# A change to a kernel

A Trainium2 kernel in raw Bass. Each change is traced through the code before it is run; then its result is given, and at the end why.

## The inputs

From the reference program:

~~~python
D_MODEL = 1024
BATCH = 1
SEQ = 256
DEPTH = 1
RET_HEADS = 4
RET_QK_DIM = 64
RET_V_DIM = 128
RET_CHUNK = 128
RET_WIDTH = RET_HEADS * RET_V_DIM
MOBA_HEADS = 8
MOBA_HEAD_DIM = 64
MOBA_WIDTH = MOBA_HEADS * MOBA_HEAD_DIM
MOBA_BLOCK = 256
MOBA_TOPK = 3
MOBA_QBLOCK = 64
REL_BUCKETS = 32
REL_MAX_DIST = 128
D_FF = -(-8 * D_MODEL // (3 * 256)) * 256
MIX_WIDTH = RET_WIDTH + MOBA_WIDTH
IN_COLS = 2 * RET_HEADS * RET_QK_DIM + 2 * RET_WIDTH + 3 * MOBA_WIDTH
EPS = 1e-6
ROPE_BASE = 10000.0
kernel_name = "hybrid_retention_moba_sandwich_block"
_drawn_inputs = setup_inputs
def setup_inputs(seed: int = 0) -> dict:
    key = jax.random.key(seed)
    ks = jax.random.split(key, 12)
    f32 = jnp.float32
    def w(k, shape, fan_in):
        return jax.random.normal(k, shape, f32) * fan_in ** -0.5
    def gain(k):
        return 1.0 + 0.02 * jax.random.normal(k, (DEPTH, D_MODEL), f32)
    return {
        "x": jax.random.normal(ks[0], (BATCH, SEQ, D_MODEL), f32),
        "w_in": w(ks[1], (DEPTH, D_MODEL, IN_COLS), D_MODEL),
        "w_out": w(ks[2], (DEPTH, MIX_WIDTH, D_MODEL), MIX_WIDTH),
        "pre_mix_norm": gain(ks[3]),
        "post_mix_norm": gain(ks[4]),
        "pre_ffn_norm": gain(ks[5]),
        "post_ffn_norm": gain(ks[6]),
        "rel_bias": 0.5 * jax.random.normal(ks[7], (REL_BUCKETS, MOBA_HEADS), f32),
        "w_gate": w(ks[8], (DEPTH, D_MODEL, D_FF), D_MODEL),
        "w_up": w(ks[9], (DEPTH, D_MODEL, D_FF), D_MODEL),
        "w_down": w(ks[10], (DEPTH, D_FF, D_MODEL), D_FF),
    }
def setup_inputs(seed=0):
    import zlib
    import numpy as np
    out = dict(_drawn_inputs(seed))
    spreads = {}
    factors = {'post_mix_norm': 3.484, 'pre_ffn_norm': 3.235, 'post_ffn_norm': 4.753}
    for name, (base, spread) in spreads.items():
        noise = np.random.default_rng([zlib.crc32(name.encode()), seed]).standard_normal(out[name].shape)
        drawn = base * np.exp(spread * noise) if base else spread * noise
        out[name] = __import__('jax').numpy.asarray(drawn.astype(out[name].dtype))
    for name, factor in factors.items():
        out[name] = (out[name] * factor).astype(out[name].dtype)
    return out
~~~

## The kernel

This version passes the check below. Parts that the changes do not touch are left out, as marked.

~~~python
import math
from contextlib import ExitStack
import numpy as np
import concourse.bass as bass
from concourse import mybir
F32 = mybir.dt.float32
F32R = mybir.dt.float32r
ALU = mybir.AluOpType
ACT = mybir.ActivationFunctionType
AX_X = mybir.AxisListType.X
P = 128
D = 1024
S = 256
NT = S // P
NK = D // P
RH, RD, RV = 4, 64, 128
MH, MD = 8, 64
MB = MH * MD // P
IN_COLS = 2 * RH * RD + 2 * RH * RV + 3 * MH * MD
DFF = -(-8 * D // (3 * 256)) * 256
EPS = 1e-6
BUCKETS, MAX_DIST = 32, 128
CW = 512
UNIT = 1024
RQK_COL, RV_COL, RG_COL, MQ_COL, MK_COL, MV_COL = range(6)
ORDER = [MQ_COL, MK_COL, MV_COL, RQK_COL, RV_COL, RG_COL]
NG = IN_COLS // CW
UPG = NK * CW // UNIT
KPU = UNIT // CW
N_IN = NG * UPG
WOUT_K = [4, 5, 6, 7, 0, 1, 2, 3]
N_OUT = len(WOUT_K)
FG = 256
NF = DFF // FG
GU = NK * 2 * FG // UNIT
DN = FG * D // (P * UNIT)
PER = GU + DN
RAW = 6
RING = 8
DRING = 4
HALVED = 3
LEAD = 5
LO_UNITS = {16: [], 17: [21], 18: [22], 19: [23, 24]}
MASKED = 1e30
REV = 2 * P + S // 2
Q_T, K_T, S0, RQK_T = 6, 9, 10, 18
PT_LAG, PV_LAG = 2, 3
RS_SLOT = {19: [0], 20: [1, 2], 21: [3]}
RS_BANK = [0, 0, 1, 0]
RPV_SLOT = {21: [0, 1], 22: [2, 3]}
MIX_T = 22
def backwards(ap):
    *outer, (step, n) = [list(d) for d in ap.ap]
    return bass.AP(ap.tensor, ap.offset + (n - 1) * step, [*outer, [-step, n]])
def hybrid_layer(nc, xt, x, g_in, g_post_mix, g_pre_ffn, g_post_ffn, rel_bias,
                 w_in, w_out, w_gu, w_dn, ident_c, rope_c, decay_c, bucket_c, bias_row, out):
    with ExitStack() as ctx:
        def sb(name, shape, dt=F32, scope=ctx):
            return scope.enter_context(nc.sbuf_tensor(name, shape, dt))
        def sem(name):
            return ctx.enter_context(nc.semaphore(name))
        raw = sb("raw", [P, RAW, UNIT])
        w_hi = sb("w_hi", [P, RING, UNIT], F32R)
        w_lo = sb("w_lo", [P, RING, UNIT], F32R)
        a_hi = sb("a_hi", [P, NK, S], F32R)
        a_lo = sb("a_lo", [P, NK, S], F32R)
        m_hi = sb("m_hi", [P, NK, S], F32R)
        m_lo = sb("m_lo", [P, NK, S], F32R)
        xs = sb("xs", [P, NT, D])
        xg = sb("xg", [P, NT, D])
        gm = sb("gm", [P, D])
        gp = sb("gp", [P, D])
        gf = sb("gf", [P, D])
        junk = sb("junk", [P, CW])
        ident = sb("ident", [P, P])
        gin = sb("gin", [P, NK])
        ms = sb("ms", [P, 4, NT, 2])
        va = sb("va", [P, 4, NT])
        rstd = sb("rstd", [P, 4, NT])
        nq = sb("nq", [P, NT])
        half = sb("half", [P, RH])
        warm = sb("warm", [P, RH])
        X_, MIX_, X1_, F_ = range(4)
        RET_ = 4
        FACTORS = [(what, t) for what in (X_, RET_, MIX_, X1_, F_) for t in range(NT)]
        with ExitStack() as attn:
            v = sb("v", [P, NT, CW], scope=attn)
            rv = sb("rv", [P, NT, CW], scope=attn)
            decay = sb("decay", [P, RH, 3 * P], scope=attn)
            rope = sb("rope", [P, NT, 3, RD // 2], scope=attn)
            lmin = sb("lmin", [P, NT, MH], scope=attn)
            esum = sb("esum", [P, NT, MH], scope=attn)
            erec = sb("erec", [P, NT, MH], scope=attn)
            rms4 = sb("rms4", [P, NT, RH], scope=attn)
            rs4 = sb("rs4", [P, NT, RH], scope=attn)
            with ExitStack() as early:
                xT = sb("xT", [P, NK, S], scope=early)
                qn = sb("qn", [P, NT, CW], scope=early)
                kn = sb("kn", [P, NT, CW], scope=early)
                rel = sb("rel", [BUCKETS + 1, MH], scope=early)
                bucket = sb("bucket", [BUCKETS + 1, REV], scope=early)
                brow = sb("brow", [MH, REV], scope=early)
            with ExitStack() as late:
                rot = sb("rot", [P, NT, CW], scope=late)
                rot_b = sb("rot_b", [P, CW], scope=late)
                rT = sb("rT", [P, 4, S], scope=late)
                rs = sb("rs", [P, RH, 3 * P], scope=late)
                with ExitStack() as mid:
                    bias = sb("bias", [P, MH, S], scope=mid)
                    qT = sb("qT", [P, MB, S], scope=mid)
                    kT = sb("kT", [P, MB, S], scope=mid)
                    pr = sb("pr", [P, 3, 3 * P], scope=mid)
# ... lines 113 to 125 left out
        bank01 = ctx.enter_context(nc.psum_tensor("bank01", [P, 2, CW], F32))
        bank23 = ctx.enter_context(nc.psum_tensor("bank23", [P, 2, CW], F32))
        bank45 = ctx.enter_context(nc.psum_tensor("bank45", [P, 2, CW], F32))
        bank67 = ctx.enter_context(nc.psum_tensor("bank67", [P, 2, CW], F32))
        pj = [bank01, bank23]
# ... lines 131 to 137 left out
        pf = [bank67, bank23]
        raw_half = [sem(f"raw_half{i}") for i in range(HALVED)]
        raw_loaded = [sem(f"raw_loaded{i}") for i in range(RAW)]
        warmed = sem("warmed")
        hi_half = sem("hi_half")
        lo_half = sem("lo_half")
        hi_ready = sem("hi_ready")
        lo_ready = sem("lo_ready")
        w_used = sem("w_used")
        d_used = sem("d_used")
        xt_loaded = [sem(f"xt_loaded{i}") for i in range(NK // KPU)]
        xt_first = sem("xt_first")
        gin_loaded = sem("gin_loaded")
        x_loaded = [sem(f"x_loaded{t}") for t in range(NT)]
        gm_loaded = sem("gm_loaded")
        gp_loaded = sem("gp_loaded")
        gf_loaded = sem("gf_loaded")
        ident_loaded = sem("ident_loaded")
        rope_loaded = sem("rope_loaded")
        decay_loaded = sem("decay_loaded")
        rel_loaded = sem("rel_loaded")
        rel_one = sem("rel_one")
        brow_done = sem("brow_done")
        brow_ready = sem("brow_ready")
        brow_stored = sem("brow_stored")
        bias_loaded = sem("bias_loaded")
        x_hi = sem("x_hi")
        x_lo = sem("x_lo")
        sq_done = sem("sq_done")
# ... lines 167 to 173 left out
        k_nat = sem("k_nat")
# ... lines 175 to 214 left out
        dn_done = sem("dn_done")
        f_done = sem("f_done")
        res_part = sem("res_part")
        res_ready = sem("res_ready")
        out_stored = sem("out_stored")
        def gu_n(g, s):
            return N_IN + N_OUT + GU + PER * (g - 1) + s
        def dn_n(g, j):
            if isinstance(g, int) and g == NF - 1:
                return N_IN + N_OUT + GU + PER * g + j
            return N_IN + N_OUT + GU + PER * g + GU + j
        assert PER == RAW
        def wait_raw(eng, n, rounds=0):
            eng.wait_ge(raw_loaded[n % RAW], 16 * rounds + 16 * (n // RAW + 1))
        def wait_factor(eng, what, t):
            eng.wait_ge(rstd_ready, FACTORS.index((what, t)) + 1)
        def wait_projection(eng, group, t):
            if t == 0:
                eng.wait_ge(proj_done, group + 1)
            else:
                eng.wait_ge(w_used, UPG * (group + 1))
        def wait_mixer(eng, t, c):
            if (t, c) == (1, 1):
                eng.wait_ge(w_used, N_IN + N_OUT)
            else:
                eng.wait_ge(wm_done, 2 * t + c + 1)
        def wait_gate_up(eng, g, t):
            if t == 0:
                eng.wait_ge(gu_done, g + 1)
            else:
                eng.wait_ge(w_used, GU * g + (N_IN + N_OUT + GU))
        def wait_down(eng, g, t):
            if t == 0:
                eng.wait_ge(dn_done, g + 1)
            else:
                eng.wait_ge(d_used, DN * g + DN)
        block = ctx.enter_context(nc.Block())
        @block.sync
        def _(sp):
            def load(n, slot, src):
                if not (isinstance(n, int) and n < RAW):
                    sp.wait_ge(lo_ready, n - RAW + 1)
                sp.dma_start(raw[:, slot, :], src).then_inc(raw_loaded[slot], 16)
            for n in range(N_IN):
                if n == 0:
                    sp.dma_start(xT[:, 0:1, :], xt[:, 0:1, :]).then_inc(xt_first, 16)
                elif n < NK // KPU:
                    sp.dma_start(xT[:, KPU * n:KPU * (n + 1), :], xt[:, KPU * n:KPU * (n + 1), :]
                                 ).then_inc(xt_loaded[n], 16)
                if 4 <= n < 4 + NT:
                    sp.dma_start(xs[:, n - 4, :], x[(n - 4) * P:(n - 3) * P, :]).then_inc(x_loaded[n - 4], 16)
                if n == 6:
                    sp.dma_start(ident[:, :], ident_c).then_inc(ident_loaded, 16)
                if n < HALVED:
                    for i in range(KPU):
                        sp.dma_start(raw[:, n, i * CW:(i + 1) * CW], w_in[n][:, i * CW:(i + 1) * CW]
                                     ).then_inc(raw_half[n] if i == 0 else raw_loaded[n], 16)
                        if (n, i) == (0, 0):
                            sp.dma_start(xT[:, 1:KPU, :], xt[:, 1:KPU, :]).then_inc(xt_loaded[0], 16)
                else:
                    load(n, n % RAW, w_in[n])
                if n == 10:
                    sp.dma_start(rope[:, :, :, :], rope_c).then_inc(rope_loaded, 16)
                if n == 12:
                    sp.dma_start(decay[:, :, :], decay_c).then_inc(decay_loaded, 16)
                if n == 14:
                    sp.dma_start(gp[:, :], g_pre_ffn.broadcast_to([P, D])).then_inc(gp_loaded, 16)
                if n == 16:
                    sp.dma_start(gm[:, :], g_post_mix.broadcast_to([P, D])).then_inc(gm_loaded, 16)
                if n == 18:
                    sp.dma_start(gf[:, :], g_post_ffn.broadcast_to([P, D])).then_inc(gf_loaded, 16)
            for i in range(N_OUT):
                load(N_IN + i, (N_IN + i) % RAW, w_out[i])
            base = N_IN + N_OUT
            for s in range(GU):
                load(base + s, (base + s) % RAW, w_gu[s])
            def group(g, n0):
                for s in range(GU):
                    load(gu_n(g, s), (n0 + s) % RAW, w_gu[GU * g + s])
                for j in range(DN):
                    load(dn_n(g - 1, j), (n0 + GU + j) % RAW, w_dn[DN * (g - 1) + j])
# ... lines 296 to 302 left out
            for t in range(NT):
                for c in range(2):
                    sp.wait_ge(res_ready, 2 * t + c + 1)
                    sp.dma_start(out[t * P:(t + 1) * P, c * CW:(c + 1) * CW],
                                 res[:, t, c * CW:(c + 1) * CW]).then_inc(out_stored, 16)
            sp.wait_ge(out_stored, 16 * 2 * NT)
        @block.gpsimd
        def _(pool):
            def factor(i):
                what, t = FACTORS[i]
                src = rms4[:, t, :] if what == RET_ else va[:, what, t:t + 1]
                dst = rs4[:, t, :] if what == RET_ else rstd[:, what, t:t + 1]
                pool.wait_ge(var_ready, i + 1)
                pool.tensor_tensor(dst, src, half[:, 0:src.shape[1]], ALU.pow).then_inc(rstd_ready, 1)
# ... lines 317 to 319 left out
            pool.wait_ge(half_ready, 1)
            pool.dma_start(rel[0:BUCKETS, :], rel_bias).then_inc(rel_loaded, 16)
            pool.dma_start(bucket[:, :], bucket_c).then_inc(rel_loaded, 16)
            for i in range(NT):
# ... lines 324 to 331 left out
            for t in range(NT):
                pool.wait_ge(x_loaded[t], 16)
                pool.tensor_tensor(xg[:, t, :], xs[:, t, :], gp[:, :], ALU.mult).then_inc(xg_ready, 1)
            pool.wait_ge(xg_ready, NT)
            pool.tensor_tensor(gp[:, :], gm[:, :], gp[:, :], ALU.mult).then_inc(xg_ready, 1)
            for what in (RET_, MIX_):
                for t in range(NT):
# ... lines 339 to 349 left out
        def _(act):
            def hi_in(n):
                wait_raw(act, n)
                if n >= RING:
                    act.wait_ge(w_used, n - RING + 1)
                act.activation(w_hi[:, n % RING, :], raw[:, n % RAW, :], ACT.Copy).then_inc(hi_ready, 1)
            squared = [0]
            def squares(what, t, c, src):
                if squared[0]:
                    act.wait_ge(sq_done, squared[0])
                squared[0] += 1
                act.activation(junk[:, 0:CW], src, ACT.Square, scale=1.0 / math.sqrt(D),
                               accum_out=ms[:, what, t, c:c + 1]).then_inc(sq_done, 1)
            act.dma_start(gin[:, :], g_in).then_inc(gin_loaded, 16)
            act.wait_ge(half_ready, 1)
            act.activation(warm[:, :], half[:, :], ACT.Copy).then_inc(warmed, 1)
            act.wait_ge(gin_loaded, 16)
            act.wait_ge(xt_first, 16)
            for i in range(NK // KPU):
                for k in range(KPU * i, KPU * (i + 1)):
                    if k == 1 or (k > 1 and k % KPU == 0):
                        act.wait_ge(xt_loaded[i], 16)
                    act.activation(a_hi[:, k, :], xT[:, k, :], ACT.Copy, scale=gin[:, k:k + 1]
                                   ).then_inc(x_hi, 1)
                    if i < HALVED:
                        cols = slice(k % KPU * CW, (k % KPU + 1) * CW)
                        if k % KPU == 0:
                            act.wait_ge(raw_half[i], 16)
                        else:
                            wait_raw(act, i)
                        act.activation(w_hi[:, i, cols], raw[:, i, cols], ACT.Copy
                                       ).then_inc(hi_half if k % KPU == 0 else hi_ready, 1)
                if i >= HALVED:
                    hi_in(i)
            hi_in(4)
            for t in range(NT):
                act.wait_ge(x_loaded[t], 16)
                for c in range(2):
                    squares(X_, t, c, xs[:, t, c * CW:(c + 1) * CW])
            act.wait_ge(brow_done, 1)
            act.activation(brow[:, :], wk[0:MH, 0, 0:REV], ACT.Copy).then_inc(brow_ready, 1)
            def rows_out(dst, group, scale, done):
                for t in range(NT):
                    wait_projection(act, group, t)
                    act.activation(dst[:, t, :], pj[group % 2][:, t, :], ACT.Copy,
                                   scale=scale(t)).then_inc(done, 1)
            def turned_out(dst, src, turned, done, order=lambda ap: ap):
                for t in range(NT):
                    act.wait_ge(turned, t + 1)
                    act.activation(dst[:, :, t * P:(t + 1) * P],
                                   order(src[:, t, :].rearrange("p (b i) -> p b i", i=P)), ACT.Copy
                                   ).then_inc(done, 1)
            def r_x(t):
                return rstd[:, X_, t:t + 1]
# ... lines 404 to 438 left out
            for t in range(NT):
                wait_projection(act, NG - 1, t)
                act.activation(gate[:, t, :], pj[1][:, t, :], ACT.Silu, scale=r_x(t)).then_inc(gate_ready, 1)
            for n in range(N_IN + LEAD, N_IN + N_OUT):
                hi_in(n)
# ... lines 444 to 450 left out
            def mixer_squares(t, c):
                wait_mixer(act, t, c)
                squares(MIX_, t, c, pm[t][:, c, :])
            def a_hi_part(t, c):
                act.wait_ge(hg_turned, 2 * t + c + 1)
                act.activation(a_hi[:, 4 * c:4 * c + 4, t * P:(t + 1) * P],
                               ph[:, c, :].rearrange("p (b i) -> p b i", i=P), ACT.Copy
                               ).then_inc(ahi_ready, 1)
            def x1_squares(t):
                for c in range(2):
                    act.wait_ge(x1_ready, 2 * t + c + 1)
                    squares(X1_, t, c, xs[:, t, c * CW:(c + 1) * CW])
# ... lines 463 to 468 left out
            def hi_gu(g, s, g0):
                n0 = gu_n(g0, s)
                wait_raw(act, n0, g - g0)
                a0 = N_IN + N_OUT + GU * g0 + s
                act.wait_ge(w_used, N_IN + N_OUT + GU * g + s - RING + 1)
                act.activation(w_hi[:, a0 % RING, :], raw[:, n0 % RAW, :], ACT.Copy).then_inc(hi_ready, 1)
            def hi_dn(g, j, g0):
                n0 = dn_n(g0, j)
                wait_raw(act, n0, g - g0)
                if not (isinstance(g, int) and DN * g + j < DRING):
                    act.wait_ge(d_used, DN * g + j - DRING + 1)
                act.activation(d_hi[:, (DN * g0 + j) % DRING, :], raw[:, n0 % RAW, :], ACT.Copy
                               ).then_inc(hi_ready, 1)
            def silu(g, t):
                wait_gate_up(act, g, t)
                if not (isinstance(g, int) and g == 0):
                    act.wait_ge(hid_ready[t], g)
                act.activation(sil[:, t, :], pg[:, t, 0:FG], ACT.Silu, scale=rstd[:, X1_, t:t + 1]
                               ).then_inc(sil_ready[t], 1)
            def h_hi_part(g, t):
                act.wait_ge(h_turned[t], g + 1)
                if not (isinstance(g, int) and g == 0):
                    wait_down(act, g - 1, t)
                act.activation(h_hi[:, t, :, :], pt[:, t, 0:FG].rearrange("p (b i) -> p b i", i=P),
                               ACT.Copy).then_inc(hhi_ready[t], 1)
            def group(g, g0, more=True):
                if more:
                    for s in range(GU - 1):
                        hi_gu(g + 1, s, g0 + 1)
                silu(g, 0)
                h_hi_part(g - 1, 1)
                if more:
                    hi_gu(g + 1, GU - 1, g0 + 1)
                for j in range(DN):
                    hi_dn(g, j, g0)
                silu(g, 1)
                h_hi_part(g, 0)
# ... lines 506 to 510 left out
            hi_gu(1, 2, 1)
            wait_factor(act, X1_, 0)
            silu(0, 0)
            hi_gu(1, 3, 1)
            x1_squares(1)
            hi_dn(0, 0, 0)
            wait_factor(act, X1_, 1)
            silu(0, 1)
            h_hi_part(0, 0)
# ... lines 520 to 531 left out
        def _(dve):
            steps = [0]
            def small(ins):
                steps[0] += 1
                ins.then_inc(stat, 1)
                dve.wait_ge(stat, steps[0])
            def lo_in(n):
                dve.wait_ge(hi_ready, n + 1)
                dve.tensor_tensor(w_lo[:, n % RING, :], raw[:, n % RAW, :],
                                  w_hi[:, n % RING, :].bitcast(F32), ALU.subtract).then_inc(lo_ready, 1)
            def factor(what, t, squared):
                dve.wait_ge(sq_done, squared)
                dve.tensor_scalar(va[:, what, t:t + 1], ms[:, what, t, 0:1], ms[:, what, t, 1:2], EPS,
                                  ALU.add, ALU.add).then_inc(var_ready, 1)
            dve.wait_ge(gin_loaded, 16)
            dve.wait_ge(xt_first, 16)
            for i in range(NK // KPU):
                for k in range(KPU * i, KPU * (i + 1)):
                    if k == 1 or (k > 1 and k % KPU == 0):
                        dve.wait_ge(xt_loaded[i], 16)
                    dve.wait_ge(x_hi, k + 1)
                    dve.scalar_tensor_tensor(out=a_lo[:, k, :], in0=xT[:, k, :], scalar=gin[:, k:k + 1],
                                             in1=a_hi[:, k, :].bitcast(F32), op0=ALU.mult,
                                             op1=ALU.subtract).then_inc(x_lo, 1)
                    if i < HALVED:
                        cols = slice(k % KPU * CW, (k % KPU + 1) * CW)
                        dve.wait_ge(hi_half if k % KPU == 0 else hi_ready, i + 1)
                        dve.tensor_tensor(w_lo[:, i, cols], raw[:, i, cols], w_hi[:, i, cols].bitcast(F32),
                                          ALU.subtract).then_inc(lo_half if k % KPU == 0 else lo_ready, 1)
                if i >= HALVED:
                    lo_in(i)
            lo_in(4)
            for t in range(NT):
                factor(X_, t, 2 * t + 2)
            wait_factor(dve, X_, NT - 1)
            dve.tensor_scalar(nq[:, :], rstd[:, X_, :], -1.0 / math.sqrt(MD), None, ALU.mult
                              ).then_inc(nq_ready, 1)
            def rotary(t):
                half = RD // 2
                r = rstd[:, X_, t:t + 1]
                src = pj[1][:, t, :].rearrange("p (n d) -> p n d", d=half)
                halves = pj[1][:, t, :].rearrange("p (n a d) -> p n a d", a=2, d=half)
                turned = rot_b[:, :].rearrange("p (n a d) -> p n a d", a=2, d=half)
                def table(i, n):
                    return rope[:, t, i:i + 1, :].broadcast_to([P, n, half])
# ... lines 577 to 585 left out
            def logits(h):
                dve.wait_ge(s_done, h + 1)
                if h >= 3:
                    dve.wait_ge(pt_done, h - 2)
                for t, (a, b) in enumerate([(0, P), (P, 3 * P)]):
                    ins = dve.tensor_tensor_reduce(out=pr[:, h % 3, a:b], in0=wk[:, 0, a:b],
                                                   in1=bias[:, h, P - t * P:S], scale=1.0,
                                                   scalar=3.0e38, op0=ALU.add, op1=ALU.min,
                                                   accum_out=lmin[:, t, h:h + 1])
                ins.then_inc(l_ready, 1)
            for u in range(N_IN):
                if 0 <= u - (S0 + 1) < MH:
# ... lines 598 to 620 left out
                if u == S0 + PV_LAG + MH:
# ... lines 622 to 624 left out
                    for t in range(NT):
                        dve.tensor_tensor(mix[:, t, CW:D].rearrange("p (h e) -> p h e", e=MD),
                                          po[:, t, :].rearrange("p (h e) -> p h e", e=MD),
                                          erec[:, t, :].unsqueeze(2).broadcast_to([P, MH, MD]),
                                          ALU.mult).then_inc(mix_ready, 1)
                if u > S0 + PT_LAG + MH:
                    lo_in(u + LEAD)
                if u == MIX_T + 1:
# ... lines 633 to 645 left out
                    for t in range(NT):
                        wait_factor(dve, RET_, t)
                        dve.tensor_tensor(ret[:, t, :].rearrange("p (h e) -> p h e", e=RV),
                                          ro[:, t, :].rearrange("p (h e) -> p h e", e=RV),
                                          rs4[:, t, :].unsqueeze(2).broadcast_to([P, RH, RV]),
                                          ALU.mult).then_inc(ret_ready, 1)
            for t in range(NT):
                dve.wait_ge(gate_ready, t + 1)
# ... lines 654 to 666 left out
            def scaled(t):
# ... lines 668 to 683 left out
                for c in range(2):
                    cols = slice(c * CW, (c + 1) * CW)
                    dve.scalar_tensor_tensor(out=xg[:, t, cols], in0=mix[:, t, cols],
                                             scalar=rstd[:, MIX_, t:t + 1], in1=xg[:, t, cols],
                                             op0=ALU.mult, op1=ALU.add).then_inc(hg_ready, 1)
            def a_lo_part(t, c):
                dve.wait_ge(ahi_ready, 2 * t + c + 1)
                dve.tensor_tensor(a_lo[:, 4 * c:4 * c + 4, t * P:(t + 1) * P],
                                  ph[:, c, :].rearrange("p (b i) -> p b i", i=P),
                                  a_hi[:, 4 * c:4 * c + 4, t * P:(t + 1) * P].bitcast(F32), ALU.subtract
                                  ).then_inc(alo_ready, 1)
            def residual(t):
                for c in range(2):
                    cols = slice(c * CW, (c + 1) * CW)
                    dve.scalar_tensor_tensor(out=mix[:, t, cols], in0=pm[t][:, c, :],
                                             scalar=rstd[:, MIX_, t:t + 1], in1=gm[:, cols],
                                             op0=ALU.mult, op1=ALU.mult).then_inc(mixn_ready, 1)
            dve.wait_ge(gm_loaded, 16)
            scaled(0)
            scaled(1)
            def lo_gu(g, s, g0):
                n0 = gu_n(g0, s)
                slot = (N_IN + N_OUT + GU * g0 + s) % RING
                dve.wait_ge(hi_ready, gu_n(g, s) + 1)
                dve.tensor_tensor(w_lo[:, slot, :], raw[:, n0 % RAW, :], w_hi[:, slot, :].bitcast(F32),
                                  ALU.subtract).then_inc(lo_ready, 1)
            def lo_dn(g, j, g0):
                n0 = dn_n(g0, j)
                slot = (DN * g0 + j) % DRING
                dve.wait_ge(hi_ready, dn_n(g, j) + 1)
                dve.tensor_tensor(d_lo[:, slot, :], raw[:, n0 % RAW, :], d_hi[:, slot, :].bitcast(F32),
                                  ALU.subtract).then_inc(lo_ready, 1)
            def hidden(g, t):
                dve.wait_ge(sil_ready[t], g + 1)
                if not (isinstance(g, int) and g == 0):
                    dve.wait_ge(h_turned[t], g)
                dve.scalar_tensor_tensor(out=hid[:, t, :], in0=pg[:, t, FG:2 * FG],
                                         scalar=rstd[:, X1_, t:t + 1], in1=sil[:, t, :],
                                         op0=ALU.mult, op1=ALU.mult).then_inc(hid_ready[t], 1)
            def h_lo_part(g, t):
                dve.wait_ge(hhi_ready[t], g + 1)
                dve.tensor_tensor(h_lo[:, t, :, :], pt[:, t, 0:FG].rearrange("p (b i) -> p b i", i=P),
                                  h_hi[:, t, :, :].bitcast(F32), ALU.subtract).then_inc(hlo_ready[t], 1)
            def group(g, g0, more=True):
                if more:
                    for s in range(GU - 1):
                        lo_gu(g + 1, s, g0 + 1)
                hidden(g, 0)
                h_lo_part(g - 1, 1)
                if more:
                    lo_gu(g + 1, GU - 1, g0 + 1)
                for j in range(DN):
                    lo_dn(g, j, g0)
                hidden(g, 1)
                h_lo_part(g, 0)
            residual(0)
            a_lo_part(1, 0)
            lo_gu(1, 0, 1)
            a_lo_part(1, 1)
            residual(1)
            lo_gu(1, 1, 1)
            factor(X1_, 0, 10)
            lo_gu(1, 2, 1)
            hidden(0, 0)
            lo_gu(1, 3, 1)
            factor(X1_, 1, 12)
            lo_dn(0, 0, 0)
            hidden(0, 1)
            h_lo_part(0, 0)
            lo_dn(0, 1, 0)
            group(1, 1)
            with dve.Fori(2, NF - 2, 2) as g:
                group(g, 2)
                group(g + 1, 3)
            group(NF - 1, NF - 1, more=False)
            h_lo_part(NF - 1, 1)
            dve.wait_ge(gf_loaded, 16)
            for t in range(NT):
# ... lines 762 to 771 left out
                for c in range(2):
                    cols = slice(c * CW, (c + 1) * CW)
                    dve.scalar_tensor_tensor(out=res[:, t, cols], in0=res[:, t, cols],
                                             scalar=rstd[:, F_, t:t + 1], in1=xs[:, t, cols],
                                             op0=ALU.mult, op1=ALU.add).then_inc(res_ready, 1)
        @block.tensor
        def _(pe):
            def product(acc, hi, lo, wh, wl, first, last):
                pe.matmul(acc, hi, wh, start=first, stop=False)
                pe.matmul(acc, hi, wl, start=False, stop=False)
                return pe.matmul(acc, lo, wh, start=False, stop=last)
            def tile(t):
                return slice(t * P, (t + 1) * P)
            def turn(dst, src, blocks, done):
                for b in range(blocks):
                    ins = pe.transpose(dst[:, b * P:(b + 1) * P], src[:, b * P:(b + 1) * P], ident[:, :])
                ins.then_inc(done, 1)
            def first_unit(u):
                for i in range(KPU):
                    k, cols = KPU * u + i, slice(i * CW, (i + 1) * CW)
                    pe.wait_ge(hi_half if i == 0 else hi_ready, u + 1)
                    for t in range(NT):
                        pe.matmul(pj[0][:, t, :], a_hi[:, k, tile(t)], w_hi[:, u, cols],
                                  start=(k == 0), stop=False)
                    pe.wait_ge(x_lo, k + 1)
                    for t in range(NT):
                        pe.matmul(pj[0][:, t, :], a_lo[:, k, tile(t)], w_hi[:, u, cols],
                                  start=False, stop=False)
                    pe.wait_ge(lo_half if i == 0 else lo_ready, u + 1)
                    for t in range(NT):
                        ins = pe.matmul(pj[0][:, t, :], a_hi[:, k, tile(t)], w_lo[:, u, cols],
                                        start=False, stop=False)
                ins.then_inc(w_used, 1)
            def head_rows(h):
                return slice(64 * (h % 2), 64 * (h % 2) + 64)
            for u in range(N_IN):
                g, s = divmod(u, UPG)
                if u < HALVED:
                    first_unit(u)
                else:
                    pe.wait_ge(lo_ready, u + 1)
                for t in range(0 if u < HALVED else NT):
                    if s == 0:
                        if g == 2:
# ... lines 816 to 822 left out
                    for i in range(KPU):
                        k = KPU * s + i
                        if g == 0 and t == 0:
                            pe.wait_ge(x_lo, k + 1)
                        ins = product(pj[g % 2][:, t, :], a_hi[:, k, tile(t)], a_lo[:, k, tile(t)],
                                      w_hi[:, u % RING, i * CW:(i + 1) * CW],
                                      w_lo[:, u % RING, i * CW:(i + 1) * CW],
                                      first=(k == 0), last=(k == NK - 1))
                    if s == UPG - 1 and t == 0:
                        ins.then_inc(proj_done, 1)
                if u >= HALVED:
                    ins.then_inc(w_used, 1)
                if u == 1:
                    pe.wait_ge(rel_one, 1)
# ... lines 837 to 867 left out
                if 0 <= u - (S0 + PV_LAG) < MH:
# ... lines 869 to 875 left out
                    pe.matmul(po[:, 1, cols], pT[:, h % 2, 2 * P:3 * P], v[:, 1, cols],
                              start=False, stop=True).then_inc(pv_done, 1)
                if u == RQK_T:
                    for t in range(NT):
                        pe.wait_ge(rot_ready, t + 1)
                        turn(bank23[:, t, :], rot[:, t, :], 4, r_turned)
                for h in RS_SLOT.get(u, []):
# ... lines 883 to 888 left out
                    else:
                        pe.wait_ge(rs_ready, 1 if h == 1 else 2)
                    pe.matmul(wk[:, RS_BANK[h], 0:2 * P], rT[rows, 2 + b, tile(0)], rT[rows, b, :],
                              start=True, stop=True)
                    pe.matmul(wk[:, RS_BANK[h], 2 * P:3 * P], rT[rows, 2 + b, tile(1)],
                              rT[rows, b, tile(1)], start=True, stop=True).then_inc(rs_done, 1)
                for h in RPV_SLOT.get(u, []):
                    cols = slice(h * RV, (h + 1) * RV)
# ... lines 897 to 901 left out
                    pe.matmul(ro[:, 1, cols], rs[:, h, 2 * P:3 * P], rv[:, 1, cols],
                              start=False, stop=True).then_inc(ro_done, 1)
                if u == MIX_T:
                    for t, b in ((0, 1), (1, 0)):
                        pe.wait_ge(mix_ready, t + 1)
                        pe.wait_ge(rs_ready, 3 if b else 4)
                        turn(wk[:, b, :], mix[:, t, CW:D], 4, mix_turned)
            def mixer(t, part, c, between=None):
                for i in range(4 * part, 4 * part + 4):
                    k, n = WOUT_K[i], N_IN + i
                    if t == 0:
                        pe.wait_ge(lo_ready, n + 1)
                    ins = product(pm[t][:, c, :], m_hi[:, k, tile(t)], m_lo[:, k, tile(t)],
                                  w_hi[:, n % RING, c * CW:(c + 1) * CW],
                                  w_lo[:, n % RING, c * CW:(c + 1) * CW],
                                  first=(i == 0), last=(i == N_OUT - 1))
                    if t == 1 and c == 1:
                        ins.then_inc(w_used, 1)
                    if between and i == 4 * part + 1:
                        between()
# ... lines 922 to 935 left out
            def turn_scaled(t, c):
                pe.wait_ge(hg_ready, 2 * t + c + 1)
                if t == 1:
                    pe.wait_ge(alo_ready, c + 1)
                turn(ph[:, c, :], xg[:, t, c * CW:(c + 1) * CW], 4, hg_turned)
# ... lines 941 to 943 left out
            def gate_up(g, t, g0, hook=None):
                if not (isinstance(g, int) and g == 0):
                    pe.wait_ge(hid_ready[t], g)
                for s in range(GU):
                    a0 = N_IN + N_OUT + GU * g0 + s
                    if t == 0:
                        pe.wait_ge(lo_ready, (gu_n(g, s) if g0 else N_IN + N_OUT + s) + 1)
                    for i in range(KPU):
                        k = KPU * s + i
# ... lines 953 to 958 left out
                    if t == 1:
                        ins.then_inc(w_used, 1)
                    elif s == GU - 1:
                        ins.then_inc(gu_done, 1)
                    if hook:
                        hook(s)
            def turn_hidden(g, t):
                pe.wait_ge(hid_ready[t], g + 1)
                if not (isinstance(g, int) and g == 0):
                    pe.wait_ge(hlo_ready[t], g)
                turn(pt[:, t, :], hid[:, t, :], DN, h_turned[t])
            def down(g, t, g0, last=False):
                pe.wait_ge(hlo_ready[t], g + 1)
                if g0 == 0:
                    pe.wait_ge(x1_ready, 2 * t + 2)
                for c in range(2):
                    for j in range(DN):
                        slot = (DN * g0 + j) % DRING
                        if t == 0 and c == 0:
                            pe.wait_ge(lo_ready, dn_n(g, j) + 1)
                        ins = product(pf[t][:, c, :], h_hi[:, t, j, :], h_lo[:, t, j, :],
                                      d_hi[:, slot, c * CW:(c + 1) * CW],
                                      d_lo[:, slot, c * CW:(c + 1) * CW],
                                      first=(g0 == 0 and j == 0), last=(last and j == DN - 1))
                        if t == 1 and c == 1 and not last:
                            ins.then_inc(d_used, 1)
                    if last:
                        ins.then_inc(f_done, 1)
                if t == 0 and not last:
                    ins.then_inc(dn_done, 1)
            def group(g, g0):
                gate_up(g, 0, g0)
                turn_hidden(g - 1, 1)
                down(g - 1, 0, g0 - 1)
                gate_up(g, 1, g0)
                turn_hidden(g, 0)
                down(g - 1, 1, g0 - 1)
            def scaled_hook(s):
                if s >= 2:
                    turn_scaled(1, s - 2)
# ... lines 999 to 1009 left out
def _bucket(n):
    exact = BUCKETS // 2
    far = exact + (np.log(np.maximum(n, 1).astype(np.float32) / np.float32(exact))
                   / np.float32(math.log(MAX_DIST / exact)) * np.float32(BUCKETS - exact)).astype(np.int32)
    return np.where(n < exact, n, np.minimum(far, BUCKETS - 1))
def _constants():
# ... lines 1016 to 1025 left out
    decay = np.ascontiguousarray(decay.transpose(1, 0, 2)).astype(np.float32)
    n = S - 1 - np.arange(REV)
    bucket = np.zeros((BUCKETS + 1, REV), np.float32)
    past = n >= 0
    bucket[_bucket(np.maximum(n, 0))[past], np.arange(REV)[past]] = -1.0
    bucket[BUCKETS, ~past] = MASKED
    return {"ident_c": ident, "rope_c": rope, "decay_c": decay, "bucket_c": bucket}
def _laid_out(i):
    def a(name):
        return np.asarray(i[name])
    x = a("x")[0]
    w_in = a("w_in")[0].reshape(UPG, KPU, P, NG, CW)[:, :, :, ORDER]
    gate = a("w_gate")[0].reshape(GU, KPU, P, NF, FG)
    up = a("w_up")[0].reshape(GU, KPU, P, NF, FG)
    return {
        "xt": x.T.reshape(NK, P, S).transpose(1, 0, 2),
        "x": x,
        "g_in": a("pre_mix_norm")[0].reshape(NK, P).T,
        "g_post_mix": a("post_mix_norm"),
        "g_pre_ffn": a("pre_ffn_norm"),
        "g_post_ffn": a("post_ffn_norm"),
        "rel_bias": a("rel_bias"),
        "w_in": w_in.transpose(3, 0, 2, 1, 4).reshape(N_IN, P, UNIT),
        "w_out": a("w_out")[0].reshape(NK, P, D)[WOUT_K],
        "w_gu": np.stack([gate, up], 4).transpose(3, 0, 2, 1, 4, 5).reshape(NF * GU, P, UNIT),
        "w_dn": a("w_down")[0].reshape(NF * DN, P, D),
    }
def kernel(**inputs):
    import concourse.bacc as bacc
    from concourse.bass_utils import run_bass_kernel_spmd
    arrays = {k: np.ascontiguousarray(v) for k, v in {**_laid_out(inputs), **_constants()}.items()}
    nc = bacc.Bacc("TRN2", target_bir_lowering=False, num_devices=1)
    args = {k: nc.dram_tensor(f"in_{k}", v.shape, mybir.dt.from_np(v.dtype), kind="ExternalInput").ap()
            for k, v in arrays.items()}
    args["bias_row"] = nc.dram_tensor("bias_row", (MH, REV), F32, kind="Internal").ap()
    args["out"] = nc.dram_tensor("out", (S, D), F32, kind="ExternalOutput").ap()
    hybrid_layer(nc, **args)
    r = run_bass_kernel_spmd(nc, [{f"in_{k}": v for k, v in arrays.items()}], core_ids=[0])
    return r.results[0]["out"].reshape(1, S, D)
~~~

## The check

Each version is built for the chip and then run in the instruction-level simulator with its race detector on. The run must end, and the outputs must be finite and agree with the reference within bounds. A version can fail by a data race, a semaphore race, a deadlock, NaN or inf, wrong values, a read of memory that it has not written, or a refusal by the build. The simulator fills memory that was never written with NaN and refuses most reads of bytes that still belong to an earlier tile.

## Change 1, to the kernel above

~~~diff
--- before.py
+++ after.py
@@ -52,7 +52,7 @@
 def backwards(ap):
     *outer, (step, n) = [list(d) for d in ap.ap]
     return bass.AP(ap.tensor, ap.offset + (n - 1) * step, [*outer, [-step, n]])
-def hybrid_layer(nc, xt, x, g_in, g_post_mix, g_pre_ffn, g_post_ffn, rel_bias,
+def hybrid_layer(nc, xt, x, g_post_mix, g_pre_ffn, g_post_ffn, rel_bias,
                  w_in, w_out, w_gu, w_dn, ident_c, rope_c, decay_c, bucket_c, bias_row, out):
     with ExitStack() as ctx:
         def sb(name, shape, dt=F32, scope=ctx):
@@ -73,7 +73,6 @@
         gf = sb("gf", [P, D])
         junk = sb("junk", [P, CW])
         ident = sb("ident", [P, P])
-        gin = sb("gin", [P, NK])
         ms = sb("ms", [P, 4, NT, 2])
         va = sb("va", [P, 4, NT])
         rstd = sb("rstd", [P, 4, NT])
@@ -94,9 +93,9 @@
             rms4 = sb("rms4", [P, NT, RH], scope=attn)
             rs4 = sb("rs4", [P, NT, RH], scope=attn)
             with ExitStack() as early:
-                xT = sb("xT", [P, NK, S], scope=early)
                 qn = sb("qn", [P, NT, CW], scope=early)
                 kn = sb("kn", [P, NT, CW], scope=early)
+                xT = sb("xT", [P, NK + NK * S], scope=early)
                 rel = sb("rel", [BUCKETS + 1, MH], scope=early)
                 bucket = sb("bucket", [BUCKETS + 1, REV], scope=early)
                 brow = sb("brow", [MH, REV], scope=early)
@@ -147,7 +146,6 @@
         d_used = sem("d_used")
         xt_loaded = [sem(f"xt_loaded{i}") for i in range(NK // KPU)]
         xt_first = sem("xt_first")
-        gin_loaded = sem("gin_loaded")
         x_loaded = [sem(f"x_loaded{t}") for t in range(NT)]
         gm_loaded = sem("gm_loaded")
         gp_loaded = sem("gp_loaded")
@@ -224,6 +222,15 @@
                 return N_IN + N_OUT + GU + PER * g + j
             return N_IN + N_OUT + GU + PER * g + GU + j
         assert PER == RAW
+        def gain(k):
+            return xT[:, k:k + 1]
+        def x_block(k):
+            return xT[:, NK + k * S:NK + (k + 1) * S]
+        def wait_x_block(eng, k):
+            if k == 0:
+                eng.wait_ge(xt_first, 16)
+            elif k == 1 or k % KPU == 0:
+                eng.wait_ge(xt_loaded[k // KPU], 16)
         def wait_raw(eng, n, rounds=0):
             eng.wait_ge(raw_loaded[n % RAW], 16 * rounds + 16 * (n // RAW + 1))
         def wait_factor(eng, what, t):
@@ -255,12 +262,10 @@
                 if not (isinstance(n, int) and n < RAW):
                     sp.wait_ge(lo_ready, n - RAW + 1)
                 sp.dma_start(raw[:, slot, :], src).then_inc(raw_loaded[slot], 16)
+            def load_x(k0, k1, done):
+                a, b = (NK + k0 * S if k0 else 0), NK + k1 * S
+                sp.dma_start(xT[:, a:b], xt[:, a:b]).then_inc(done, 16)
             for n in range(N_IN):
-                if n == 0:
-                    sp.dma_start(xT[:, 0:1, :], xt[:, 0:1, :]).then_inc(xt_first, 16)
-                elif n < NK // KPU:
-                    sp.dma_start(xT[:, KPU * n:KPU * (n + 1), :], xt[:, KPU * n:KPU * (n + 1), :]
-                                 ).then_inc(xt_loaded[n], 16)
                 if 4 <= n < 4 + NT:
                     sp.dma_start(xs[:, n - 4, :], x[(n - 4) * P:(n - 3) * P, :]).then_inc(x_loaded[n - 4], 16)
                 if n == 6:
@@ -269,8 +274,13 @@
                     for i in range(KPU):
                         sp.dma_start(raw[:, n, i * CW:(i + 1) * CW], w_in[n][:, i * CW:(i + 1) * CW]
                                      ).then_inc(raw_half[n] if i == 0 else raw_loaded[n], 16)
-                        if (n, i) == (0, 0):
-                            sp.dma_start(xT[:, 1:KPU, :], xt[:, 1:KPU, :]).then_inc(xt_loaded[0], 16)
+                        if n == 0:
+                            load_x(i, i + 1, xt_first if i == 0 else xt_loaded[0])
+                        elif i == 0:
+                            load_x(KPU * n, KPU * (n + 1), xt_loaded[n])
+                elif n < NK // KPU:
+                    load_x(KPU * n, KPU * (n + 1), xt_loaded[n])
+                    load(n, n % RAW, w_in[n])
                 else:
                     load(n, n % RAW, w_in[n])
                 if n == 10:
@@ -360,17 +370,10 @@
                 squared[0] += 1
                 act.activation(junk[:, 0:CW], src, ACT.Square, scale=1.0 / math.sqrt(D),
                                accum_out=ms[:, what, t, c:c + 1]).then_inc(sq_done, 1)
-            act.dma_start(gin[:, :], g_in).then_inc(gin_loaded, 16)
             act.wait_ge(half_ready, 1)
             act.activation(warm[:, :], half[:, :], ACT.Copy).then_inc(warmed, 1)
-            act.wait_ge(gin_loaded, 16)
-            act.wait_ge(xt_first, 16)
             for i in range(NK // KPU):
                 for k in range(KPU * i, KPU * (i + 1)):
-                    if k == 1 or (k > 1 and k % KPU == 0):
-                        act.wait_ge(xt_loaded[i], 16)
-                    act.activation(a_hi[:, k, :], xT[:, k, :], ACT.Copy, scale=gin[:, k:k + 1]
-                                   ).then_inc(x_hi, 1)
                     if i < HALVED:
                         cols = slice(k % KPU * CW, (k % KPU + 1) * CW)
                         if k % KPU == 0:
@@ -379,6 +382,8 @@
                             wait_raw(act, i)
                         act.activation(w_hi[:, i, cols], raw[:, i, cols], ACT.Copy
                                        ).then_inc(hi_half if k % KPU == 0 else hi_ready, 1)
+                    wait_x_block(act, k)
+                    act.activation(a_hi[:, k, :], x_block(k), ACT.Copy, scale=gain(k)).then_inc(x_hi, 1)
                 if i >= HALVED:
                     hi_in(i)
             hi_in(4)
@@ -543,21 +548,18 @@
                 dve.wait_ge(sq_done, squared)
                 dve.tensor_scalar(va[:, what, t:t + 1], ms[:, what, t, 0:1], ms[:, what, t, 1:2], EPS,
                                   ALU.add, ALU.add).then_inc(var_ready, 1)
-            dve.wait_ge(gin_loaded, 16)
-            dve.wait_ge(xt_first, 16)
             for i in range(NK // KPU):
                 for k in range(KPU * i, KPU * (i + 1)):
-                    if k == 1 or (k > 1 and k % KPU == 0):
-                        dve.wait_ge(xt_loaded[i], 16)
-                    dve.wait_ge(x_hi, k + 1)
-                    dve.scalar_tensor_tensor(out=a_lo[:, k, :], in0=xT[:, k, :], scalar=gin[:, k:k + 1],
-                                             in1=a_hi[:, k, :].bitcast(F32), op0=ALU.mult,
-                                             op1=ALU.subtract).then_inc(x_lo, 1)
                     if i < HALVED:
                         cols = slice(k % KPU * CW, (k % KPU + 1) * CW)
                         dve.wait_ge(hi_half if k % KPU == 0 else hi_ready, i + 1)
                         dve.tensor_tensor(w_lo[:, i, cols], raw[:, i, cols], w_hi[:, i, cols].bitcast(F32),
                                           ALU.subtract).then_inc(lo_half if k % KPU == 0 else lo_ready, 1)
+                    wait_x_block(dve, k)
+                    dve.wait_ge(x_hi, k + 1)
+                    dve.scalar_tensor_tensor(out=a_lo[:, k, :], in0=x_block(k), scalar=gain(k),
+                                             in1=a_hi[:, k, :].bitcast(F32), op0=ALU.mult,
+                                             op1=ALU.subtract).then_inc(x_lo, 1)
                 if i >= HALVED:
                     lo_in(i)
             lo_in(4)
@@ -741,8 +743,8 @@
             lo_gu(1, 0, 1)
             a_lo_part(1, 1)
             residual(1)
+            factor(X1_, 0, 10)
             lo_gu(1, 1, 1)
-            factor(X1_, 0, 10)
             lo_gu(1, 2, 1)
             hidden(0, 0)
             lo_gu(1, 3, 1)
@@ -790,16 +792,17 @@
                 for i in range(KPU):
                     k, cols = KPU * u + i, slice(i * CW, (i + 1) * CW)
                     pe.wait_ge(hi_half if i == 0 else hi_ready, u + 1)
+                    pe.wait_ge(x_hi, k + 1)
                     for t in range(NT):
                         pe.matmul(pj[0][:, t, :], a_hi[:, k, tile(t)], w_hi[:, u, cols],
                                   start=(k == 0), stop=False)
+                    pe.wait_ge(lo_half if i == 0 else lo_ready, u + 1)
+                    for t in range(NT):
+                        pe.matmul(pj[0][:, t, :], a_hi[:, k, tile(t)], w_lo[:, u, cols],
+                                  start=False, stop=False)
                     pe.wait_ge(x_lo, k + 1)
                     for t in range(NT):
-                        pe.matmul(pj[0][:, t, :], a_lo[:, k, tile(t)], w_hi[:, u, cols],
-                                  start=False, stop=False)
-                    pe.wait_ge(lo_half if i == 0 else lo_ready, u + 1)
-                    for t in range(NT):
-                        ins = pe.matmul(pj[0][:, t, :], a_hi[:, k, tile(t)], w_lo[:, u, cols],
+                        ins = pe.matmul(pj[0][:, t, :], a_lo[:, k, tile(t)], w_hi[:, u, cols],
                                         start=False, stop=False)
                 ins.then_inc(w_used, 1)
             def head_rows(h):
@@ -1038,9 +1041,9 @@
     gate = a("w_gate")[0].reshape(GU, KPU, P, NF, FG)
     up = a("w_up")[0].reshape(GU, KPU, P, NF, FG)
     return {
-        "xt": x.T.reshape(NK, P, S).transpose(1, 0, 2),
+        "xt": np.concatenate([a("pre_mix_norm")[0].reshape(NK, P).T,
+                              x.T.reshape(NK, P, S).transpose(1, 0, 2).reshape(P, NK * S)], 1),
         "x": x,
-        "g_in": a("pre_mix_norm")[0].reshape(NK, P).T,
         "g_post_mix": a("post_mix_norm"),
         "g_pre_ffn": a("pre_ffn_norm"),
         "g_post_ffn": a("post_ffn_norm"),
~~~

### Trace

1. Hunks in order.
- Signature: `g_in` goes.
- The tile `gin` [P, 8] (32 bytes a partition) goes.
- `xT` becomes a flat [P, 2056] tile and moves behind `qn` and `kn` in `early`.
- `gin_loaded` goes.
- `gain`, `x_block` and `wait_x_block` are added.
- SP: `load_x`, with the x loads now behind the weight halves; semaphores `xt_first`, `xt_loaded`.
- ACT: the `gin` DMA and its waits go; `w_hi` halves come before `a_hi` blocks.
- DVE: the same exchange for `w_lo` and `a_lo`.
- DVE: `factor(X1_, 0, 10)` moves ahead of `lo_gu(1, 1, 1)`.
- PE `first_unit`: an `x_hi` wait is added; the `w_lo` product precedes the `a_lo` product (bank01).
- Host: gain columns are joined in front of `xt`.

2. Does each load bring what its waiter expects? NK = 8, S = 256, KPU = 2. `load_x(0, 1, xt_first)` moves columns 0:264, that is 8 gains and block 0. `load_x(1, 2, xt_loaded[0])` moves 264:520. n=1 moves blocks 2-3 (520:1032) under `xt_loaded[1]`, n=2 blocks 4-5. At n=3, which is not below HALVED, the `elif` moves blocks 6-7 (1544:2056), then still calls `load(3, ...)`. Each semaphore has one DMA and reaches 16. `wait_x_block` waits at k=0 on `xt_first`, k=1 on `xt_loaded[0]`, k=2, 4, 6 on 1, 2, 3; k=3, 5, 7 ride on the preceding wait of the same engine. Every byte is covered.

3. Is `gain(k)` written before its first read? ACT and DVE both meet k=0 first and wait `xt_first` there; the gains are in that same DMA. The host array has gains [128, 8] from `.reshape(NK, P).T`, then [128, 2048]; shapes join on axis 1. `x_block(k)` is [P, 256] against `a_hi[:, k, :]` [P, 256], and `gain(k)` is a [P, 1] fp32 pointer scalar in SBUF, starting at partition 0 like the tensor. Legal for both engines. No printed line still names `gin`.

4. Does the ACT/DVE exchange create a cycle? ACT in the loop waits only on DMAs. DVE at i=0 waits `hi_half` >= 1, then `x_hi` >= 1; then `hi_ready` >= 1 and `x_hi` >= 2. ACT issues in that order: half, a_hi 0, half, a_hi 1. At i=3 both do blocks 6, 7 and then unit 3, with `hi_ready` 4. `lo_ready` counts 1, 2, 3, 4 as before, and SP's load of unit 6 waits `lo_ready` >= 1, which comes after both halves of unit 0 were read. No cycle, no early overwrite.

5. PE `first_unit`. For u=0, i=0: `hi_half` 1, `x_hi` 1, hi x hi with `start` on both banks; then `lo_half` 1 and hi x `w_lo`; then `x_lo` 1 and `a_lo` x `w_hi`. For u=2, i=1: `hi_ready` 3, `x_hi` 6, `lo_ready` 3, `x_lo` 6. The new `x_hi` wait matters, since `hi_ready` is now raised ahead of the a_hi block; it is present. Only k=0 carries `start`, one per bank, so later products add. `w_used` rises on the last matmul; matmuls complete in program order, as the Trainium skill states under TensorE, so the count still covers all reads.

6. The overlay is the serious change. Offsets from the `early` base, bytes: `qn` 0-4096, `kn` 4096-8192, `xT` 8192-16416, `rel` 16416-16448, `bucket` to 17984, `brow` to 19520. Over it: `rot` 0-4096, `rot_b` 4096-6144, `rT` 6144-10240, `rs` 10240-16384, `bias` 16384-24576. New pairs: `rot` on `qn`, `rot_b` on `kn`, `rT` on `kn` and `xT`, `rs` on `xT`, and `bias` on the last 32 bytes of `xT`.

7. Can `rotary` write `rot` while `qn` is still read? `qn` and `kn` are turned by PE at `Q_T` = 6 and `K_T` = 9. `rotary` reads group 3 in `pj[1]`, finished at u=15, so its data dependence is behind both turns in PE order. Its wait is among left-out lines, but this projection input needs one. `rT` comes from `r_turned` at u=18 and `rs` from later scores; both follow PE's `x_lo` waits up to 8, and hence all reads of `xT`.

8. Can the `bias` load land on bytes 16384-16416 while DVE still reads block 7 of `xT`? These are columns 248-255 of block 7. PE's `brow` matmul at u=1 has seen only `x_lo` up to 4, and ACT's `brow` copy waits on no later DVE work. So `brow_ready` alone would not order DVE's read at k=7. ACT's own read is earlier in its FIFO.

9. What else precedes the load on the Pool queue? `for i in range(NT):` is printed right after the `bucket` load, and its body begins the left-out lines 324 to 331. The X_ factors must come before the RET_ and MIX_ loop, and `factor(i)` is indexed by i; `factor(0)` and `factor(1)` wait `var_ready` 1 and 2. DVE raises those after block 7, `lo_in(3)` and `lo_in(4)`, on a strict FIFO. The exact position of the bias DMA is left out; the printed order points to it behind that loop. A small risk remains here and nowhere is it shown to be realised.

10. The moved `factor(X1_, 0, 10)`. It needs `sq_done` 10: four X_, four MIX_, two for X1_ t=0. ACT reaches `wait_factor(act, X1_, 0)` after `hi_gu(1, 2, 1)`, so those squares stand before or around it. Could they hang on `lo_gu(1, 1, 1)`, which gives `lo_ready` 38? Unit 38 (`gu_n(1, 2)`) loads at `lo_ready` >= 33 and unit 39 at 34; the first load needing 38 is unit 43, in group 2. `x1_ready` rests on `residual(0)`, already issued. `w_used` 30 or 31 needs the mixer, and 31 also DVE's `scaled(0)`, which stands before the moved line. No cycle, and the `var_ready` order t=0, t=1 is kept.

11. Space: `gin` frees 32 bytes, `xT` grows by 32 inside `early`, which ends at 19520, below `late`, at least 37376 with `pr`. Permanent use falls by 32; offsets stay multiples of 32.

12. Weighing. No certain fault was met. The riskiest new access is the `bias` DMA over the tail of `xT`; the Pool wait `pool.wait_ge(var_ready, i + 1)` closes it, given the printed loop ahead of it. Should that order be otherwise, a data race would be the first fault. The forecast is a pass.

Verdict before the run: it passes the check (chance of passing: 87 in 100).

### Result

The version passed the check.

## Why change 1 passed

A near version failed with a data race:

~~~text
RaceCondition: Single-core race (core 0)
WRITE(kn) without proper synchronization with prior op WRITE(bias) that updates bias_loaded to 16, but this WRITE only waited on bias_loaded >= 0. The prior op is SDMA packets on SWDGE queue 0 (qPoolDynamic) engines 0,1,2,3,4,5,6,7,8,9,10,11,12,13,14,15 (#3 on engine 0).
Prior Instruction I-321 :  PL DMACopy wait:S[brow_stored]>=16 out=[dt.float32@bias_set:[[2048, 128], [256, 8], [1, 256]]] in=[dt.float32@bias_row_set:[[1, 128], [384, 8], [1, 256]]] queue=qPoolDynamic mode=Copy oob_is_err=True cce_op=AluOpType.bypass single_packet=False ant_dge_precooked=False  update:S[bias_loaded]+=16
[cut]
~~~

From that version to this one:

~~~diff
--- before.py
+++ after.py
@@ -94,7 +94,7 @@
             rs4 = sb("rs4", [P, NT, RH], scope=attn)
             with ExitStack() as early:
-                xT = sb("xT", [P, NK + NK * S], scope=early)
                 qn = sb("qn", [P, NT, CW], scope=early)
                 kn = sb("kn", [P, NT, CW], scope=early)
+                xT = sb("xT", [P, NK + NK * S], scope=early)
                 rel = sb("rel", [BUCKETS + 1, MH], scope=early)
                 bucket = sb("bucket", [BUCKETS + 1, REV], scope=early)
~~~

The easiest break is the 32 bytes that `xT` gained. `late` places `rot`, `rot_b`, `rT` and `rs` in its first 16384 bytes, so `bias` starts at 16384, and whichever of `qn`, `kn`, `xT` stands last reaches 16416 and lies under it.

In the near version `kn` is last, at 12320-16416. The message pairs the bias DMA, which waits `brow_stored`, with a later `WRITE(kn)` that waited on `bias_loaded >= 0`. That write is likely the `rows_out` copy on ACT, which the printed order places behind the brow copy that lets the bias row out. Nothing orders it after the load.

Here `xT = sb("xT", [P, NK + NK * S], scope=early)` stands last, and `kn` ends at 8192. The shared bytes are columns 248-255 of block 7. Their load and ACT's read precede ACT's `brow_ready` increment. DVE's read precedes its `var_ready` increments, which Pool's `factor` awaits, likely ahead of the bias DMA (its place is left out). In the kernel before the change the three tiles ended exactly at 16384.

The rule, from the message and the code's layout: tiles sharing bytes need a wait or an explicit drain between a compute engine's access to those bytes and a DMA's or another engine's access to them when one of the two is a write.

On a chip. No chip run of this version is shown, and a pass in the simulator leaves that open.

The trace in hindsight. The forecast was right. Steps 8 and 9 decided it: they found the 32 shared bytes and ordered DVE's last read before the bias load through `var_ready`. Step 6 is false in "New pairs: ... `rT` on `kn` and `xT`": before the change `xT` lay at 0-8192 and `rT` at 6144-10240, so `rT` already overlapped `xT`; only `rT` on `kn` is new. Steps 7, 9 and 10 rest partly on left-out lines: the turns of `qn` and `kn`, the place of the bias DMA, and the squares before `wait_factor(act, X1_, 0)`. The pass settles step 9's doubt for the simulator's race detector.

To carry over. When a tile grows or moves in a region that a later scope reuses, add up the offsets in bytes and find which old tile reaches under each new one; a tile whose last read is ordered by a wait before the new tile's load can sit there, and for one written later the load needs a wait for its last use.
